# A change to a kernel

A Trainium2 kernel in raw Bass. Each change is traced through the code before it is run; then its result is given, and at the end why.

## The inputs

From the reference program:

~~~python
D_MODEL = 1024
BATCH = 1
SEQ = 256
DEPTH = 1
DEC_BATCH = 1
DEC_SEQ = 64
PAST_LEN = 128
CHUNK = 64
A_HEADS = 8
A_DK = 128
A_DV = 128
D_A = A_HEADS * A_DK
D_B = D_MODEL // 2
CONV_K = 31
N_EXPERTS = 16
N_GROUPS = 4
EXP_PER_GROUP = N_EXPERTS // N_GROUPS
TOP_K = 2
D_FF = D_MODEL
MASK_SCORE = -1.0e4
N_IN = 4 * D_A + 2 * D_B + 2 * D_MODEL
SPLITS = [D_A, 2 * D_A, 3 * D_A, 4 * D_A, 4 * D_A + D_B, 4 * D_A + 2 * D_B,
          4 * D_A + 2 * D_B + D_MODEL]
DN_ALPHA = (2 * DEPTH) ** 0.25
DN_BETA = (8 * DEPTH) ** -0.25
LN_EPS = 1e-5
kernel_name = "hgrn2_conformer_gated_moe_stream_step"
_drawn_inputs = setup_inputs
def setup_inputs(seed: int = 0) -> dict:
    key = jax.random.key(seed)
    ks = jax.random.split(key, 32)
    n = lambda i, s: jax.random.normal(ks[i], s, jnp.float32)
    return {
        "x_prompt": n(0, (BATCH, SEQ, D_MODEL)),
        "x_sample": n(1, (DEC_BATCH, DEC_SEQ, D_MODEL)),
        "state_hgrn": 0.3 * n(2, (DEPTH, DEC_BATCH, A_HEADS, A_DK, A_DV)),
        "state_conv": 0.5 * n(3, (DEPTH, DEC_BATCH, CONV_K - 1, D_B)),
        "ln_in_g": 1.0 + 0.05 * n(4, (D_MODEL,)),
        "ln_in_b": 0.05 * n(5, (D_MODEL,)),
        "w_in": n(6, (DEPTH, D_MODEL, N_IN)) * D_MODEL ** -0.5,
        "lb_logits": 0.5 * n(7, (DEPTH, D_A)),
        "hg_norm_g": 1.0 + 0.05 * n(8, (DEPTH, A_DV)),
        "w_o_a": n(9, (DEPTH, D_A, D_MODEL)) * (D_A ** -0.5 * DN_BETA),
        "conv_w": n(10, (DEPTH, CONV_K, D_B)) * CONV_K ** -0.5,
        "conv_b": 0.02 * n(11, (DEPTH, D_B)),
        "cn_g": 1.0 + 0.05 * n(12, (DEPTH, D_B)),
        "cn_b": 0.05 * n(13, (DEPTH, D_B)),
        "w_o_b": n(14, (DEPTH, D_B, D_MODEL)) * (D_B ** -0.5 * DN_BETA),
        "w_out": n(15, (DEPTH, D_MODEL, D_MODEL)) * (D_MODEL ** -0.5 * DN_BETA),
        "ln1_g": 1.0 + 0.05 * n(16, (DEPTH, D_MODEL)),
        "ln1_b": 0.05 * n(17, (DEPTH, D_MODEL)),
        "w_router": n(18, (D_MODEL, N_EXPERTS)) * D_MODEL ** -0.5,
        "router_bias": 0.01 * n(19, (N_EXPERTS,)),
        "w_gate_e": n(20, (DEPTH, N_EXPERTS, D_MODEL, D_FF)) * D_MODEL ** -0.5,
        "w_up_e": n(21, (DEPTH, N_EXPERTS, D_MODEL, D_FF)) * D_MODEL ** -0.5,
        "w_down_e": n(22, (DEPTH, N_EXPERTS, D_FF, D_MODEL)) * (D_FF ** -0.5 * DN_BETA),
        "ln2_g": 1.0 + 0.05 * n(23, (DEPTH, D_MODEL)),
        "ln2_b": 0.05 * n(24, (DEPTH, D_MODEL)),
    }
def setup_inputs(seed=0):
    import zlib
    import numpy as np
    out = dict(_drawn_inputs(seed))
    spreads = {}
    factors = {'state_hgrn': 6.875, 'hg_norm_g': 4.051, 'conv_b': 4.279, 'cn_g': 4.054, 'cn_b': 3.331}
    for name, (base, spread) in spreads.items():
        noise = np.random.default_rng([zlib.crc32(name.encode()), seed]).standard_normal(out[name].shape)
        drawn = base * np.exp(spread * noise) if base else spread * noise
        out[name] = __import__('jax').numpy.asarray(drawn.astype(out[name].dtype))
    for name, factor in factors.items():
        out[name] = (out[name] * factor).astype(out[name].dtype)
    return out
~~~

## The kernel

This version passes the check below. Parts that the changes do not touch are left out, as marked.

~~~python
from contextlib import ExitStack
import concourse.bass as bass
from concourse import mybir
F32 = mybir.dt.float32
BF16 = mybir.dt.bfloat16
I32 = mybir.dt.int32
ALU = mybir.AluOpType
ACT = mybir.ActivationFunctionType
AX_X = mybir.AxisListType.X
P = 128
D = 1024
KT = D // P
SEQ, DEC = 256, 64
T = SEQ + DEC
HEADS = 8
DB = 512
CT = DB // P
TAPS = 31
HALO = TAPS - 1
UW = HALO + SEQ + HALO + DEC
CW = UW - HALO
NE = 16
GR = 4
CAP = 64
PAIRS = NE // 2
ROUNDS = T // CAP
RING = 4
EPS = 1e-5
ALPHA = 2.0 ** 0.25
QSCALE = float(P) ** -0.5
MASK_SCORE = -1.0e4
TILES = [(0, 128), (128, 128), (256, 64)]
# ... lines 33 to 35 left out
COFF = {"ident": 0, "reset": 128, "tri": 128 + T, "i64": 256 + T, "i16": 320 + T, "i4": 336 + T}
CWID = 340 + T
Q0, F0, V0, G0, UA0, UB0, GA0, GB0 = 0, D, 2 * D, 3 * D, 4 * D, 4 * D + DB, 5 * D, 6 * D
# ... lines 39 to 43 left out
    for t0, _ in TILES:
# ... lines 45 to 55 left out
class Chain:
    def __init__(self, eng, sem, per=0):
        self.eng, self.sem, self.per, self.base, self.n = eng, sem, per, 0, 0
    def turn(self, i):
        self.base, self.n = (i * self.per if self.per else 0), 0
    def __call__(self, ins):
        self.n += 1
        ins.then_inc(self.sem, 1)
        self.eng.wait_ge(self.sem, self.base + self.n)
    def end(self):
        assert self.n == self.per, (self.n, self.per)
def signal(eng, ins, sem, value):
    ins.then_inc(sem, 1)
    eng.wait_ge(sem, value)
def build(nc, a, o):
    with ExitStack() as ctx:
        def sb(name, shape, dt=F32):
            return ctx.enter_context(nc.sbuf_tensor(name, shape, dt))
        def sem(name):
            return ctx.enter_context(nc.semaphore(name))
        ring = sb("ring", [P, RING, 2, 4, D])
        slots = ring[:, RING - 1].rearrange("p b k n -> p b (k n)")
        cst = sb("cst", [P, CWID])
        ones_t = sb("ones", [P, P])
        ones = ones_t[:, :]
# ... lines 81 to 90 left out
        stats = sb("stats", [P, 3, 2, 6])
        mv = sb("mv", [P, 3, 2])
        rstd3 = sb("rstd3", [P, 3])
# ... lines 94 to 96 left out
        ar = sb("ar", [P, AR])
        ps = ctx.enter_context(nc.psum_tensor("ps", [P, 8, 512], F32))
# ... lines 99 to 107 left out
        tri = cst[:, COFF["tri"]:COFF["tri"] + P]
        i64 = cst[:, COFF["i64"]:COFF["i64"] + CAP]
        i16 = cst[:, COFF["i16"]:COFF["i16"] + NE]
        i4 = cst[:, COFF["i4"]:COFF["i4"] + GR]
        x0f, gb0, rows_a, hrows_a, maskf = carve(0, 3 * D, 2 * D, DB, P, 8 * P)
        x0 = x0f.rearrange("p (t n) -> p t n", t=3)
        gb0 = gb0.rearrange("p (g n) -> p g n", g=2)
# ... lines 115 to 123 left out
        X = [ring[:, 0, b].rearrange("p k n -> p (k n)")[:, 0:XW] for b in range(2)]
        mTf, sgbf, sgtf, t12f, cnf, csq = carve(0, KT * T, KT * T, 2 * T, 2 * T, CT * T, CT * CW)
        gb1f, ncv = carve(7680, 2 * D, 2 * DB)
        crs = acc
        mT = mTf.rearrange("p (k n) -> p k n", k=KT)
        sgb = sgbf.rearrange("p (k n) -> p k n", k=KT)
        sgt = sgtf.rearrange("p (b n) -> p b n", b=2)
        t12 = t12f.rearrange("p (b n) -> p b n", b=2)
        cn = cnf.rearrange("p (c n) -> p c n", c=CT)
        csq = csq.rearrange("p (c n) -> p c n", c=CT)
        ncv = ncv.rearrange("p (s n) -> p s n", s=2)
        gb1 = gb1f.rearrange("p (g n) -> p g n", g=2)
        x1 = mid[:, 0:3 * D].rearrange("p (t n) -> p t n", t=3)
        g2 = mid[:, 3 * D:4 * D]
        x1T = xT
        b2, yaccf, wrt, rb, L16, S16, Z16, M16, N16, O1, O2, GT16, PS6, G3, G4, rt, cur, cnt, cnti, eXT, ehs, eh, ehT, eos, ePm, eGm, eGT = carve(
            0, D, 3 * D, KT * NE, NE, *[48] * 8, 72, 24, 24, 144, 18, 20, 4, KT * P, D, D, KT * P, D, 384, 384, 384)
        yacc = yaccf.rearrange("p (t n) -> p t n", t=3)
        eXT, ehT = (v.rearrange("p (k n) -> p k n", k=KT) for v in (eXT, ehT))
        ePm, eGm, eGT = (v.rearrange("p (t n) -> p t n", t=3) for v in (ePm, eGm, eGT))
        wrt = wrt.rearrange("p (k n) -> p k n", k=KT)
# ... lines 145 to 148 left out
        rt = rt.rearrange("p (w t n) -> p w t n", w=3, t=3)
        cur = cur.rearrange("p (w t e) -> p w t e", w=3, t=3)
        flag = cnti[:, 0:1].bitcast(I32)
        const_in, mask_in, rows_in, hrows_in, gb0_in = (sem(n) for n in ("const_in", "mask_in", "rows_in", "hrows_in", "gb0_in"))
        x_in = [sem(f"x_in{t}") for t in range(3)]
# ... lines 154 to 162 stand in the diff
        names = ("f_done q_done g_done v_done e_ready ls_ready w_ready k_ready b_ready dr_ready dl_ready kexp_ready E_ready q_sb gc_ready gx_ready sg_ready "
                 "eb_ready kde_ready xr_ready xl_ready a_done am_ready as_ready qeb_ready kdec_ready kT_done kT_sb s_done sa_sb o_done "
                 "osq_ready rms_done rstd_ready rstd_exp o_out so_ready so_stored hc_dve hp_dve hc_act hp_act hc_pool hp_pool ho_dve v_sb round")
        h = {n: sem(n) for n in names.split()}
        tailT_done, tail_sb, tail_stored = sem("tailT_done"), sem("tail_sb"), sem("tail_stored")
        cmean_done, cdiff_ready, csq_ready, cvar_done, crs_ready, cz_ready, cn_ready = (
# ... lines 169 to 182 stand in the diff
        w_in, w_oa, w_ob, w_out = a["w_in"][0], a["w_o_a"][0], a["w_o_b"][0], a["w_out"][0]
        w_in_k = w_in.rearrange("(k p) n -> p k n", p=P)
# ... lines 185 to 195 stand in the diff
        def bcast(v, n):
            return v.rearrange("(o n) -> o n", o=1).to_broadcast([P, n])
        @block.sync
        def _(sp):
            sp.dma_start(x0[:, 0, :], xp[0]).then_inc(x_in[0], 16)
            sp.dma_start(x0[:, 1, :], xp[1]).then_inc(x_in[1], 16)
            sp.dma_start(x0[0:DEC, 2, :], xs).then_inc(x_in[2], 16)
            sp.dma_start(cst[:, :], a["consts"]).then_inc(const_in, 16)
            sp.dma_start(gb0[:, 0, :], bcast(a["ln_in_g"], D)).then_inc(gb0_in, 16)
            sp.dma_start(gb0[:, 1, :], bcast(a["ln_in_b"], D)).then_inc(gb0_in, 16)
            sp.dma_start(rows_a[0:TAPS, :], a["conv_w"][0]).then_inc(rows_in, 16)
            sp.dma_start(rows_a[31:32, :], a["conv_b"]).then_inc(rows_in, 16)
            sp.dma_start(rows_a[32:33, :], a["cn_g"]).then_inc(rows_in, 16)
            sp.dma_start(rows_a[33:34, :], a["cn_b"]).then_inc(rows_in, 16)
            sp.dma_start(rows_a[34:64, :], a["state_conv"][0, 0]).then_inc(rows_in, 16)
            sp.dma_start(hrows_a[0:8, :], a["lb_logits"].rearrange("o (h n) -> (o h) n", h=8)).then_inc(hrows_in, 16)
            sp.dma_start(hrows_a[8:9, :], a["hg_norm_g"]).then_inc(hrows_in, 16)
# ... lines 213 to 222 stand in the diff
                    sp.dma_start(sh[:, b, s], cols(first, c)).then_inc(wh_in[b], 16)
            def load_state(i, b):
                sp.dma_start(hSst[:, b, :], a["state_hgrn"][0, 0, bass.ds(2 * i + b, 1)].rearrange("o p n -> (o p) n")).then_inc(st_in[b], 16)
            def load_tail(i, b):
                c = 2 * i + b
                sp.dma_start(stl[:, b, 0:8], cols(GA0, c)).then_inc(wt_in[b], 16)
                sp.dma_start(stl[:, b, 8:16], cols(GB0, c)).then_inc(wt_in[b], 16)
                sp.dma_start(stl[:, b, 16:24], w_oa_k[:, :, bass.ds(c * P, P)]).then_inc(wt_in[b], 16)
            for b in range(2):
                load_head(0, b)
# ... lines 233 to 238 stand in the diff
                    load_head(i, b)
                    sp.wait_ge(h["so_ready"], 2 * i + b - 1)
                    sp.wait_ge(h["o_done"], 2 * i + b - 1)
# ... lines 242 to 275 stand in the diff
            with sp.Fori(1, PAIRS // 2) as i:
                for g in range(12):
                    sp.wait_ge(e["group_used"], 12 * i + g - RING + 1)
                    load_group(i, g)
            sp.wait_ge(routed, 1)
            more = sp.value_load(flag[0:1, :], min_val=0, max_val=1)
            with sp.If(more != 0):
                with sp.Fori(1, ROUNDS) as r:
                    with sp.Fori(0, PAIRS // 2) as i:
                        for g in range(12):
                            sp.wait_ge(e["group_used"], 6 * PAIRS * r + 12 * i + g - RING + 1)
                            load_group(i, g)
        @block.tensor
        def _(pe):
            def mm(out, lhsT, rhs, start, stop):
                return pe.matmul(out, lhsT, rhs, start=start, stop=stop)
# ... lines 292 to 295 left out
            for c in range(CT):
                pe.transpose(ps[:, 7, c * 64:c * 64 + 64], rows_a[0:64, c * P:c * P + P], ident[0:64, 0:64])
            pe.transpose(ps[:, 7, 256:265], hrows_a[0:9, :], ident[0:9, 0:9]).then_inc(rowsT_done, 1)
            def to_features(src, ready, done, copied, banks):
                for t, (_, n) in enumerate(TILES):
                    pe.wait_ge(ready, t + 1)
                    for hf in range(2):
                        bank = banks[2 * t + hf]
                        if bank in banks[:2 * t + hf]:
                            pe.wait_ge(copied, banks.index(bank) + 1)
                        for k in range(4):
                            last = pe.transpose(ps[:, bank, k * P:k * P + n], src[0:n, t, (4 * hf + k) * P:(4 * hf + k + 1) * P], ident[0:n, 0:n])
                        last.then_inc(done, 1)
            to_features(x0, x0_ready, x0T_done, x0T_sb, X0_BANKS)
            def project(bank, w):
                for k in range(KT):
                    last = mm(ps[:, bank, 0:T], w[:, k, :], xT[:, k, :], k == 0, k == KT - 1)
                return last
            pe.wait_ge(x0T_sb, 6)
            def cur_f(i, b, first):
# ... lines 316 to 318 left out
                project(0, sh[:, b, 0]).then_inc(h["f_done"], 1)
            def cur_q(i, b, first, after_rms):
# ... lines 321 to 324 left out
                project(1, sh[:, b, 1]).then_inc(h["q_done"], 1)
            def cur_g(i, b, first):
                if not first:
                    pe.wait_ge(h["sg_ready"], 2 * i + b)
                project(2, sh[:, b, 2]).then_inc(h["g_done"], 1)
            def cur_v(i, b, first):
                if not first:
                    pe.wait_ge(h["v_sb"], 2 * i + b)
                for t, (t0, n) in enumerate(TILES):
                    for k in range(KT):
                        last = mm(ps[0:n, 3, t * P:t * P + P], xT[:, k, t0:t0 + n], sh[:, b, 3, k, :], k == 0, k == KT - 1)
                last.then_inc(h["v_done"], 1)
            def levels(i, b, t, first):
                t0, n = TILES[t]
# ... lines 339 to 343 left out
                for lv in range(8):
# ... lines 345 to 352 left out
                    last = mm(ps[0:n, 4 + lv // 4, (lv % 4) * P:(lv % 4) * P + n], lo, ro, True, True)
                last.then_inc(h["a_done"], 1)
            def prev_kT(i, b, first):
# ... lines 356 to 358 left out
                for t, (t0, n) in enumerate(TILES):
                    last = pe.transpose(ps[0:n, 7, t * P:t * P + P], hkde[:, t0:t0 + n], ident)
                last.then_inc(h["kT_done"], 1)
            def prev_states(i, b):
# ... lines 363 to 365 left out
                for t, (t0, n) in enumerate(TILES):
                    last = mm(ps[:, 7, t * P:t * P + P], hkT[0:n, t, :], hV[0:n, t, :], True, True)
                last.then_inc(h["s_done"], 1)
            def prev_out(i, b, first):
# ... lines 370 to 379 left out
                mm(ps[:, 6, 256:320], hSst[:, b, :], hqeb[:, 256:320], True, False)
                pe.wait_ge(h["as_ready"], 3 * n1 + 3)
                mm(ps[:, 6, 256:320], hV[0:64, 2, :], hAS[0:64, 2, 0:64], False, True).then_inc(h["o_done"], 1)
            def rms(i, b):
# ... lines 384 to 386 left out
                mm(ps[:, 1, 0:T], ones, hosq, True, True).then_inc(h["rms_done"], 1)
# ... lines 388 to 408 left out
            last_rms = False
            head_turn((0, 0), None, None, first=True)
            head_turn((0, 1), (0, 0), None, first_prev=True)
            with pe.Fori(1, 4) as i:
# ... lines 413 to 423 stand in the diff
            prev_kT(3, 1, False)
            levels(3, 1, 2, False)
            prev_states(3, 1)
            pe.wait_ge(h["rstd_ready"], 7)
# ... lines 428 to 434 left out
            mm(ps[:, 4, 0:T], ones, hosq, True, True).then_inc(h["rms_done"], 1)
# ... lines 436 to 439 left out
            def tail(i, b, first):
# ... lines 441 to 443 left out
                for s, src in enumerate((xT, xT, oT)):
                    if first and s == 2 and b == 0:
                        pe.wait_ge(u_ready, 4)
                    for k in range(KT):
                        last = mm(ps[:, 3 * b + s, 0:T], stl[:, b, 8 * s + k, :], src[:, k, :], k == 0, k == KT - 1)
                last.then_inc(t_done, 1)
# ... lines 450 to 455 left out
            for c in range(CT):
                last = mm(ps[:, 6, 0:CW], ones, cT[:, c, :], c == 0, c == CT - 1)
            last.then_inc(cmean_done, 1)
            tail(3, 0, False)
            pe.wait_ge(csq_ready, 1)
            for c in range(CT):
                last = mm(ps[:, 7, 0:CW], ones, csq[:, c, :], c == 0, c == CT - 1)
            last.then_inc(cvar_done, 1)
            tail(3, 1, False)
            pe.wait_ge(crs_ready, 1)
            for s in range(2):
                for c in range(CT):
                    last = pe.transpose(ps[0:HALO, 6 + s, c * P:c * P + P], utail[:, c, s, :], ident)
# ... lines 469 to 491 stand in the diff
                    if b == 1:
                        last.then_inc(mix_done, 1)
            to_features(x1, x1_ready, x1T_done, x1T_sb, X1_BANKS)
            pe.wait_ge(x1T_sb, 6)
            pe.wait_ge(wrt_in, 16)
            for t, (t0, n) in enumerate(TILES):
                for k in range(KT):
                    last = mm(ps[0:n, 4, t * NE:t * NE + NE], x1T[:, k, t0:t0 + n], wrt[:, k, :], k == 0, k == KT - 1)
            last.then_inc(logit_done, 1)
# ... lines 501 to 507 stand in the diff
            def both(bank, lhs, g):
                for kk in range(4):
                    k = 4 * (g % 2) + kk
                    for hf in range(2):
                        for m in range(2):
                            last = mm(ps[64 * m:64 * m + 64, bank + hf, :], lhs[:, k, 64 * m:64 * m + 64], ring[:, g % RING, m, kk, hf * 512:hf * 512 + 512],
                                      k == 0, k == KT - 1)
                return last
            def group(g, i):
                pe.wait_ge(group_in[g % RING], 32 * (12 // RING) * i + 32 * (g // RING) + 32)
            def expert_pair(i, b, first):
                n = 2 * i + b
                pe.wait_ge(e["pick_ready"], n + 1)
                if not first:
                    pe.wait_ge(e["y_added"], 6 * n)
                for k in range(KT):
# ... lines 524 to 529 stand in the diff
                pe.wait_ge(e["eXT_a"], n + 1)
                pe.wait_ge(e["eXT_b"], n + 1)
                for g in range(6 * b, 6 * b + 4):
                    group(g, i)
                    both(0 if g < 6 * b + 2 else 2, eXT, g).then_inc(e["group_used"], 1)
                pe.wait_ge(e["eh_ready"], n + 1)
                for k in range(KT):
                    last = pe.transpose(ps[:, 4 + k // 4, (k % 4) * P:(k % 4) * P + P], eh[:, k * P:k * P + P], ident)
                last.then_inc(e["ehT_done"], 1)
                pe.wait_ge(e["ehT_a"], n + 1)
                pe.wait_ge(e["ehT_b"], n + 1)
                pe.wait_ge(e["eGT_sb"], n + 1)
                for g in range(6 * b + 4, 6 * b + 6):
                    group(g, i)
                    both(6, ehT, g).then_inc(e["group_used"], 1)
                pe.wait_ge(e["eos_ready"], n + 1)
                for t, (_, c) in enumerate(TILES):
                    for hf in range(2):
                        j = 2 * t + hf
                        if j >= 4:
                            pe.wait_ge(e["y_added"], 6 * n + j - 3)
                        mm(ps[0:c, 2 + j % 4, :], eGT[:, t, 0:c], eos[:, hf * 512:hf * 512 + 512], True, True).then_inc(e["y_done"], 1)
# ... lines 552 to 563 left out
        def _(act):
            step = Chain(act, act_step)
# ... lines 566 to 573 left out
            def copy_features(dst, done, copied, banks):
                for t, (t0, n) in enumerate(TILES):
                    for hf in range(2):
                        act.wait_ge(done, 2 * t + hf + 1)
                        src = ps[:, banks[2 * t + hf], :].rearrange("p (k n) -> p k n", k=4)[:, :, 0:n]
# ... lines 579 to 625 left out
            def tile_exp(i, b, first):
# ... lines 627 to 631 left out
                for t, (t0, c) in enumerate(TILES):
                    last = act.activation(hkde[:, t0:t0 + c], hb[:, t0:t0 + c], ACT.Exp, scale=-1.0, bias=hb[:, t0 + c - 1:t0 + c])
# ... lines 634 to 697 left out
            def conv_gate(i, b):
                n = 2 * i + b
                act.wait_ge(u_done, n + 1)
# ... lines 701 to 709 left out
            def tail(i, b, first=False):
                n = 2 * i + b
                act.wait_ge(t_done, n + 1)
# ... lines 713 to 715 left out
                dst = sgb[:, bass.ds(n, 1), :].rearrange("p o n -> p (o n)")
                signal(act, act.activation(dst, ps[:, 3 * b + 1, 0:T], ACT.Sigmoid), sgt_ready, 2 * n + 2)
# ... lines 718 to 726 left out
            act.wait_ge(cvar_done, 1)
            step(act.activation(crs, ps[:, 7, 0:CW], ACT.Ln, bias=eps1[:, :], scale=1.0 / DB))
            signal(act, act.activation(crs, crs, ACT.Exp, scale=-0.5), crs_ready, 1)
            act.wait_ge(cz_ready, 1)
            for c in range(CT):
                for s, (dst, src) in enumerate(((slice(0, SEQ), slice(0, SEQ)), (slice(SEQ, T), slice(SEQ + HALO, CW)))):
                    signal(act, act.activation(cn[:, c, dst], cT[:, c, src], ACT.Silu, scale=vt[:, c, 32:33], bias=vt[:, c, 33:34]), cn_ready, 2 * c + s + 1)
            tail(3, 1)
            act.wait_ge(tailT_done, 1)
            for s in range(2):
# ... lines 737 to 751 stand in the diff
                act.wait_ge(e["eGT_done"], n + 1)
                signal(act, act.activation(eGT[:, :, :].rearrange("p t n -> p (t n)")[:, 0:T], ps[:, 6, 0:T], ACT.Copy), e["eGT_sb"], n + 1)
                act.wait_ge(e["group_used"], 6 * n + 2)
                signal(act, act.activation(ehs, ps[:, 0:2, :].rearrange("p b n -> p (b n)"), ACT.Silu), e["silu_ready"], n + 1)
                act.wait_ge(e["ehT_done"], n + 1)
                signal(act, act.activation(ehT[:, 0:4, :], ps[:, 4, :].rearrange("p (k n) -> p k n", k=4), ACT.Copy), e["ehT_a"], n + 1)
                act.wait_ge(e["group_used"], 6 * n + 6)
                signal(act, act.activation(eos, ps[:, 6:8, :].rearrange("p b n -> p (b n)"), ACT.Copy), e["eos_ready"], n + 1)
# ... lines 760 to 766 left out
            rstd_of(var2, rstd2, step)
            act.wait_ge(tail_stored, 32)
            act.wait_ge(h["so_stored"], 256)
            for t, (t0, c) in enumerate(TILES):
                act.wait_ge(y_ready, t + 1)
                dst = o["y_prompt"][0, t0:t0 + c] if t < 2 else o["y_sample"][0]
                act.dma_start(dst, yacc[0:c, t, :]).then_inc(y_stored, 16)
            act.wait_ge(y_stored, 48)
        @block.gpsimd
        def _(pool):
            cc = Chain(pool, h["hc_pool"], 12)
            pc = Chain(pool, h["hp_pool"], 6)
            def key_decay(i, b):
# ... lines 780 to 782 left out
                for lv, hs in enumerate(LV):
# ... lines 784 to 786 left out
                    ins = pool.tensor_tensor(xv, bv[:, :, hs - 1:hs].to_broadcast([P, w // (2 * hs), hs]), bv[:, :, 0:hs], ALU.subtract)
# ... lines 788 to 790 left out
            def key_side(i, b):
# ... lines 792 to 794 left out
                for lv, hs in enumerate(LV):
# ... lines 796 to 798 left out
                    ins = pool.tensor_tensor(xv, xv, kv, ALU.mult)
# ... lines 800 to 803 left out
            def level_sums(i, b, tiles, first):
# ... lines 805 to 807 left out
                for t in tiles:
# ... lines 809 to 815 left out
                    pc(pool.tensor_tensor(am[:, lo:lo + left, 0:w], am[:, lo:lo + left, 0:w], am[:, lo + 4:lo + 4 + left, 0:w], ALU.add))
                    rest = 2
                    pc(pool.tensor_tensor(am[:, lo:lo + rest, 0:w], am[:, lo:lo + rest, 0:w], am[:, lo + 2:lo + 2 + rest, 0:w], ALU.add))
                    signal(pool, pool.tensor_tensor(hAS[0:w, t, 0:w], am[:, lo, 0:w], am[:, lo + 1, 0:w], ALU.add), h["as_ready"], 3 * n + t + 1)
# ... lines 820 to 839 left out
        def _(dve):
            step = Chain(dve, dve_step)
            step(dve.memset(one1[:, :], 1.0))
            step(dve.memset(eps1[:, :], EPS))
            step(dve.memset(mv[:, :, :], 1.0))
            step(dve.memset(ones, 1.0))
            signal(dve, dve.memset(uc[:, :, 0:HALO], 0.0), setup_done, 1)
# ... lines 847 to 856 stand in the diff
                ins = dve.bn_aggr(mv[0:n, t, :], stats[0:n, t, :, :].rearrange("p s n -> p (s n)"))
# ... lines 858 to 865 stand in the diff
            step(dve.tensor_copy(vt[:, :, :].rearrange("p c n -> p (c n)"), ps[:, 7, 0:256]))
            step(dve.tensor_copy(hv[:, :], ps[:, 7, 256:265]))
            step(dve.tensor_tensor(lb[:, :], hv[:, 0:8], hv[:, 0:8], ALU.subtract))
            signal(dve, dve.tensor_scalar(olb[:, :], lb[:, :], -1.0, 1.0, ALU.mult, ALU.add), params_ready, 1)
            dve.wait_ge(x0T_done, 6)
            cc = Chain(dve, h["hc_dve"], 15)
            pc = Chain(dve, h["hp_dve"], 1)
            def forget_in(i, b, first):
# ... lines 874 to 876 left out
                cc(dve.scalar_tensor_tensor(hls, ps[:, 0, 0:T], 0.0, he, ALU.min, ALU.subtract))
                if not first:
                    dve.wait_ge(h["a_done"], 3 * n - 3)
                signal(dve, dve.tensor_tensor(hk[:, b, :], hls, ps[:, 0, 0:T], ALU.subtract), h["ls_ready"], n + 1)
                cc(dve.tensor_tensor(hls, hls, hw, ALU.add))
# ... lines 882 to 884 left out
                signal(dve, dve.tensor_tensor_scan(hb, reset, hls, 0.0, ALU.mult, ALU.add), h["b_ready"], n + 1)
            def level_decay(i, b):
                n = 2 * i + b
                for lv, hs in enumerate(LV):
# ... lines 889 to 891 left out
                    ins = dve.tensor_tensor(xv[:, :, hs:2 * hs], bv[:, :, hs:2 * hs], bv[:, :, hs - 1:hs].to_broadcast([P, w // (2 * hs), hs]), ALU.subtract)
                    if lv < 6:
                        cc(ins)
                signal(dve, ins, h["dr_ready"], n + 1)
# ... lines 896 to 907 left out
            def query_side(i, b):
# ... lines 909 to 911 left out
                for lv, hs in enumerate(LV):
# ... lines 913 to 915 left out
                    ins = dve.tensor_tensor(xv, xv, qv, ALU.mult)
# ... lines 917 to 1021 left out
            step(dve.tensor_scalar(crs, ps[:, 6, 0:CW], 1.0 / DB, None, ALU.mult))
            for c in range(CT):
                ins = dve.tensor_tensor(cT[:, c, :], cT[:, c, :], crs, ALU.subtract)
                if c < CT - 1:
                    step(ins)
            signal(dve, ins, cdiff_ready, 1)
            tail(3, 0)
            dve.wait_ge(crs_ready, 1)
            for c in range(CT):
                ins = dve.tensor_tensor(cT[:, c, :], cT[:, c, :], crs, ALU.mult)
                if c < CT - 1:
                    step(ins)
            signal(dve, ins, cz_ready, 1)
            tail(3, 1)
            step(dve.tensor_scalar(alI, ident, ALPHA, None, ALU.mult))
            bc = Chain(dve, mb_step)
            for d in range(KT):
                dve.wait_ge(yb_done, d + 1)
                bc(dve.tensor_tensor(t12[:, d % 2, :], ps[:, (1, 2, 4, 5)[d % 4], 0:T], sgb[:, d, :], ALU.mult))
                signal(dve, dve.tensor_tensor(mT[:, d, :], mT[:, d, :], t12[:, d % 2, :], ALU.add), mb_ready, d + 1)
            def stats1(t, n):
                dve.wait_ge(mix_done, t + 1)
# ... lines 1044 to 1060 stand in the diff
                rs(dve.tensor_copy(L16[0:n, t, :], ps[0:n, 4, t * NE:t * NE + NE]))
            mx = cnt[:, 0:3]
            w3 = [P, 3, NE]
            def b3(v):
                return v.rearrange("p (t o) -> p t o", o=1).to_broadcast(w3)
            def bi(v):
                return v.rearrange("p (o n) -> p o n", o=1).to_broadcast(w3)
            rs(dve.tensor_reduce(mx, L16, AX_X, ALU.max))
            signal(dve, dve.tensor_tensor(L16, L16, b3(mx), ALU.subtract), lmax_ready, 1)
            dve.wait_ge(lexp_ready, 1)
            rs(dve.tensor_reduce(mx, L16, AX_X, ALU.add))
            rs(dve.reciprocal(mx, mx))
            rs(dve.tensor_tensor(S16, L16, b3(mx), ALU.mult))
            dve.wait_ge(rb_in, 16)
            rs(dve.tensor_tensor(Z16, S16, bi(rb), ALU.add))
            zg = Z16.rearrange("p t (g s) -> p (t g) s", g=GR)
            rs(dve.tensor_tensor(PS6[:, :, 0:3], zg[:, :, 0:3], zg[:, :, 1:4], ALU.add))
            rs(dve.tensor_tensor(PS6[:, :, 3:5], zg[:, :, 0:2], zg[:, :, 2:4], ALU.add))
            rs(dve.tensor_tensor(PS6[:, :, 5:6], zg[:, :, 0:1], zg[:, :, 3:4], ALU.add))
            gsc, gone = G3[:, 0:3, :], G3[:, 3:6, :]
            rs(dve.tensor_reduce(gsc.rearrange("p t g -> p (t g)"), PS6, AX_X, ALU.max))
            def first_best(score, one, idx, n, work):
# ... lines 1083 to 1085 left out
                rs(dve.tensor_reduce(mx, score, AX_X, ALU.max))
                rs(dve.tensor_tensor(one, score, bb(mx), ALU.is_equal))
                rs(dve.tensor_scalar(work, one, -1.0e3, 1.0e3, ALU.mult, ALU.add))
                rs(dve.tensor_tensor(work, work, ib, ALU.add))
                rs(dve.tensor_reduce(mx, work, AX_X, ALU.min))
                rs(dve.tensor_tensor(one, work, bb(mx), ALU.is_equal))
            first_best(gsc, gone, i4, GR, G4[:, 0:3, :])
            def by_group(v):
                return v.rearrange("p t (g o) -> p (t g) o", o=1).to_broadcast([P, 3 * GR, NE // GR])
            mg = M16.rearrange("p t (g s) -> p (t g) s", g=GR)
            rs(dve.tensor_tensor(mg, zg, by_group(gone), ALU.mult))
            rs(dve.tensor_scalar(G4[:, 0:3, :], gone, -MASK_SCORE, MASK_SCORE, ALU.mult, ALU.add))
            rs(dve.tensor_tensor(mg, mg, by_group(G4[:, 0:3, :]), ALU.add))
            first_best(M16, O1, i16, NE, N16)
            rs(dve.scalar_tensor_tensor(M16, O1, -1.0e9, M16, ALU.mult, ALU.add))
            first_best(M16, O2, i16, NE, N16)
            rs(dve.tensor_tensor(O1, O1, O2, ALU.add))
            rs(dve.tensor_tensor(GT16, O1, S16, ALU.mult))
            rs(dve.tensor_reduce(mx, GT16, AX_X, ALU.add))
            rs(dve.reciprocal(mx, mx))
            rs(dve.tensor_tensor(rt[:, 2], GT16, b3(mx), ALU.mult))
            rs(dve.memset(O1[64:128, 2, :], 0.0))
            rs(dve.memset(rt[64:128, 2, 2, :], 0.0))
            signal(dve, dve.tensor_copy(rt[:, 1], O1), chosen, 1)
            dve.wait_ge(pos_done, 1)
            rs(dve.tensor_copy(rt[:, 0], ps[:, 5, 0:3 * NE].rearrange("p (t n) -> p t n", t=3)))
# ... lines 1112 to 1130 stand in the diff
                dve.wait_ge(e["eXT_done"], n + 1)
                signal(dve, dve.tensor_copy(eXT[:, 4:8, :], ps[:, 5, :].rearrange("p (k n) -> p k n", k=4)), e["eXT_b"], n + 1)
                dve.wait_ge(e["group_used"], 6 * n + 4)
                dve.wait_ge(e["silu_ready"], n + 1)
                signal(dve, dve.tensor_tensor(eh, ehs, ps[:, 2:4, :].rearrange("p b n -> p (b n)"), ALU.mult), e["eh_ready"], n + 1)
                dve.wait_ge(e["ehT_done"], n + 1)
                signal(dve, dve.tensor_copy(ehT[:, 4:8, :], ps[:, 5, :].rearrange("p (k n) -> p k n", k=4)), e["ehT_b"], n + 1)
                for t, (_, c) in enumerate(TILES):
                    for hf in range(2):
                        j = 2 * t + hf
# ... lines 1141 to 1146 stand in the diff
            with dve.If(more != 0):
                with dve.Fori(1, ROUNDS) as r:
                    dve.tensor_scalar(rt[:, 0], rt[:, 0], float(-CAP), None, ALU.add).then_inc(h["round"], 1)
                    with dve.Fori(0, PAIRS) as p:
# ... lines 1151 to 1165 stand in the diff
_OUTS = [("y_prompt", (1, SEQ, D)), ("y_sample", (1, DEC, D)), ("new_hgrn_prompt", (1, 1, HEADS, P, P)), ("new_conv_prompt", (1, 1, HALO, DB)),
         ("new_hgrn_sample", (1, 1, HEADS, P, P)), ("new_conv_sample", (1, 1, HALO, DB))]
def kernel(**inputs):
    import numpy as _np
    import concourse.bacc as _bacc
# ... lines 1171 to 1182 left out
    return tuple(r.results[0][f"out_{name}"] for name, _ in _OUTS)
~~~

## The check

Each version is built for the chip and then run in the instruction-level simulator with its race detector on. The run must end, and the outputs must be finite and agree with the reference within bounds. A version can fail by a data race, a semaphore race, a deadlock, NaN or inf, wrong values, a read of memory that it has not written, or a refusal by the build. The simulator fills memory that was never written with NaN and refuses most reads of bytes that still belong to an earlier tile.

## Change 1, to the kernel above

~~~diff
--- before.py
+++ after.py
@@ -154,9 +154,9 @@
         setup_done, dve_step, act_step = sem("setup_done"), sem("dve_step"), sem("act_step")
         var0, rstd0, x0_ready, x0T_done, x0T_sb = (sem(n) for n in ("var0", "rstd0", "x0_ready", "x0T_done", "x0T_sb"))
         rowsT_done, params_ready = sem("rowsT_done"), sem("params_ready")
-        wu_in = [sem(f"wu_in{b}") for b in range(2)]
+        wu_in = [sem(f"wu_in{c}") for c in range(CT)]
         u_done, sgu_ready, u_ready, conv_done, conv_step = (sem(n) for n in ("u_done", "sgu_ready", "u_ready", "conv_done", "conv_step"))
-        wb_in = [sem(f"wb_in{b}") for b in range(2)]
+        wb_in = sem("wb_in")
         yb_done, mb_ready, mb_step = sem("yb_done"), sem("mb_ready"), sem("mb_step")
         wh_in = [sem(f"wh_in{b}") for b in range(2)]
         st_in = [sem(f"st_in{b}") for b in range(2)]
@@ -169,14 +169,14 @@
             sem(n) for n in ("cmean_done", "cdiff_ready", "csq_ready", "cvar_done", "crs_ready", "cz_ready", "cn_ready"))
         wt_in = [sem(f"wt_in{b}") for b in range(2)]
         t_done, sgt_ready, m_ready, m_step = (sem(n) for n in ("t_done", "sgt_ready", "m_ready", "m_step"))
-        wo_in = [sem(f"wo_in{b}") for b in range(2)]
+        wo_in = sem("wo_in")
         gb1_in, gb2_in, wrt_in, rb_in = (sem(n) for n in ("gb1_in", "gb2_in", "wrt_in", "rb_in"))
         mix_done, var1, rstd1, x1_ready, x1T_done, x1T_sb = (sem(n) for n in ("mix_done", "var1", "rstd1", "x1_ready", "x1T_done", "x1T_sb"))
-        mix_tile, var1t = sem("mix_tile"), sem("var1t")
+        yacc_ready = sem("yacc_ready")
         logit_done, route_step, lmax_ready, lexp_ready, chosen, pos_done, routed = (
             sem(n) for n in ("logit_done", "route_step", "lmax_ready", "lexp_ready", "chosen", "pos_done", "routed"))
         group_in = [sem(f"group_in{g}") for g in range(RING)]
-        names = ("group_used pick_ready eXT_done eXT_a eXT_b eGT_done eGT_sb gate_done up_done silu_ready eh_ready ehT_done ehT_a ehT_b "
+        names = ("group_used pick_ready gpick_ready eXT_done eXT_a eXT_b eGT_done eGT_sb gate_done up_done silu_ready eh_ready ehT_done ehT_a ehT_b "
                  "down_done eos_ready y_done y_added e_dve e_act")
         e = {n: sem(n) for n in names.split()}
         var2, rstd2, y_ready, y_stored, norm_step, norm_act = (sem(n) for n in ("var2", "rstd2", "y_ready", "y_stored", "norm_step", "norm_act"))
@@ -185,11 +185,11 @@
         w_oa_k = w_oa.rearrange("(k p) n -> p k n", p=P)
         w_ob_k = w_ob.rearrange("(k p) n -> p k n", p=P)
         w_out_k = w_out.rearrange("(k p) n -> p k n", p=P)
-        su = slots[:, :, 0:2048].rearrange("p b (s k n) -> p b s k n", s=2, k=KT)
+        su = ring[:, 1].rearrange("p b k n -> p (b k n)").rearrange("p (c s k n) -> p c s k n", c=CT, s=2, k=KT)
         sh = slots[:, :, :].rearrange("p b (s k n) -> p b s k n", s=4, k=KT)
-        sob = slots[:, :, 0:2048].rearrange("p b (k n) -> p b k n", n=DB)
+        sob = ring[:, 2, 0]
         stl = slots[:, :, 0:24 * P].rearrange("p b (k n) -> p b k n", n=P)
-        so = slots[:, :, :].rearrange("p b (k n) -> p b k n", n=D)
+        so = ring[:, 1].rearrange("p b k n -> p (b k) n")
         xp = a["x_prompt"][0].rearrange("(t p) n -> t p n", p=P)
         xs = a["x_sample"][0]
         block = ctx.enter_context(nc.Block())
@@ -213,10 +213,9 @@
             sp.dma_start(maskf, a["masks"]).then_inc(mask_in, 16)
             def cols(first, c):
                 return w_in_k[:, :, bass.ds(first + c * P, P)]
-            def load_u(i, b):
-                c = 2 * i + b
-                sp.dma_start(su[:, b, 0], cols(UA0, c)).then_inc(wu_in[b], 16)
-                sp.dma_start(su[:, b, 1], cols(UB0, c)).then_inc(wu_in[b], 16)
+            def load_u(c):
+                sp.dma_start(su[:, c, 0], cols(UA0, c)).then_inc(wu_in[c], 16)
+                sp.dma_start(su[:, c, 1], cols(UB0, c)).then_inc(wu_in[c], 16)
             def load_head(i, b):
                 c = 2 * i + b
                 for s, first in enumerate((F0, Q0, G0, V0)):
@@ -233,6 +232,9 @@
             sp.wait_ge(x0T_done, 6)
             for b in range(2):
                 load_state(0, b)
+            for c in range(CT):
+                load_u(c)
+            sp.dma_start(sob, w_ob_k).then_inc(wb_in, 16)
             with sp.Fori(1, 4) as i:
                 for b in range(2):
                     sp.wait_ge(h["v_done"], 2 * i + b - 1)
@@ -242,34 +244,34 @@
                     load_state(i, b)
             for b in range(2):
                 sp.wait_ge(h["v_done"], 7 + b)
-                load_u(0, b)
-            for b in range(2):
-                sp.wait_ge(u_done, b + 1)
-                load_u(1, b)
-            for b in range(2):
-                sp.wait_ge(u_done, 3 + b)
                 load_tail(0, b)
+            sp.wait_ge(u_done, 4)
+            sp.dma_start(so, w_out_k).then_inc(wo_in, 16)
             with sp.Fori(1, 4) as i:
                 for b in range(2):
                     sp.wait_ge(t_done, 2 * i + b - 1)
                     load_tail(i, b)
-            for b in range(2):
-                sp.wait_ge(t_done, 7 + b)
-                sp.dma_start(sob[:, b], w_ob_k[:, :, b * DB:b * DB + DB]).then_inc(wb_in[b], 16)
-            for b in range(2):
-                sp.wait_ge(yb_done, 4 * b + 4)
-                sp.dma_start(so[:, b], w_out_k[:, 4 * b:4 * b + 4, :]).then_inc(wo_in[b], 16)
+            sp.wait_ge(cvar_done, 1)
             sp.dma_start(gb1[:, 0, :], bcast(a["ln1_g"][0], D)).then_inc(gb1_in, 16)
             sp.dma_start(gb1[:, 1, :], bcast(a["ln1_b"][0], D)).then_inc(gb1_in, 16)
+            sp.wait_ge(cn_ready, 8)
+            sp.dma_start(g2, bcast(a["ln2_g"][0], D)).then_inc(gb2_in, 16)
             wg, wu, wd = (a[n][0].rearrange("e (s k p) n -> s p e k n", p=P, s=2) for n in ("w_gate_e", "w_up_e", "w_down_e"))
             def load_group(i, g):
                 src = (wg, wu, wd)[g % 6 // 2][g % 2]
                 for m in range(2):
                     sp.dma_start(ring[:, g % RING, m], src[:, bass.ds(4 * i + 2 * (g // 6) + m, 1)].rearrange("p o k n -> p (o k) n")).then_inc(group_in[g % RING], 16)
-            for g in range(RING - 1):
-                load_group(0, g)
+            load_group(0, 0)
+            sp.wait_ge(t_done, 8)
+            load_group(0, 3)
+            sp.wait_ge(yb_done, 8)
+            load_group(0, 2)
+            sp.wait_ge(mb_ready, 8)
+            sp.dma_start(wrt, a["w_router"].rearrange("(k p) n -> p k n", p=P)).then_inc(wrt_in, 16)
+            sp.dma_start(rb, bcast(a["router_bias"], NE)).then_inc(rb_in, 16)
             sp.wait_ge(mix_done, 3)
-            load_group(0, 3)
+            load_group(0, 1)
+            sp.dma_start(b2, bcast(a["ln2_b"][0], D)).then_inc(gb2_in, 16)
             for g in range(RING, 12):
                 sp.wait_ge(e["group_used"], g - RING + 1)
                 load_group(0, g)
@@ -413,11 +415,11 @@
                 head_turn((i, 0), (i - 1, 1), (i - 1, 0))
                 head_turn((i, 1), (i, 0), (i - 1, 1))
             def conv_proj(i, b):
-                pe.wait_ge(wu_in[b], i * 32 + 32)
+                pe.wait_ge(wu_in[2 * i + b], 32)
                 if i:
                     pe.wait_ge(u_ready, b + 1)
-                project(2 * b, su[:, b, 0])
-                project(2 * b + 1, su[:, b, 1]).then_inc(u_done, 1)
+                project(2 * b, su[:, 2 * i + b, 0])
+                project(2 * b + 1, su[:, 2 * i + b, 1]).then_inc(u_done, 1)
             rms(3, 0)
             levels(3, 1, 0, False)
             levels(3, 1, 1, False)
@@ -469,23 +471,22 @@
             last.then_inc(tailT_done, 1)
             pe.wait_ge(m_ready, 7)
             pe.wait_ge(cn_ready, 8)
+            pe.wait_ge(wb_in, 16)
             for d in range(KT):
-                if d % 4 == 0:
-                    pe.wait_ge(wb_in[d // 4], 16)
                 if d == 2:
                     pe.wait_ge(m_ready, 8)
                 if d >= 4:
                     pe.wait_ge(mb_ready, d - 3)
                 for k in range(CT):
-                    last = mm(ps[:, (1, 2, 4, 5)[d % 4], 0:T], sob[:, d // 4, k, (d % 4) * P:(d % 4) * P + P], cn[:, k, :], k == 0, k == CT - 1)
+                    last = mm(ps[:, (1, 2, 4, 5)[d % 4], 0:T], sob[:, k, d * P:d * P + P], cn[:, k, :], k == 0, k == CT - 1)
                 last.then_inc(yb_done, 1)
             pe.wait_ge(mb_ready, 8)
+            pe.wait_ge(wo_in, 16)
             for b in range(2):
-                pe.wait_ge(wo_in[b], 16)
                 for t, (t0, n) in enumerate(TILES):
                     for k in range(4 * b, 4 * b + 4):
                         for hf in range(2):
-                            last = mm(ps[0:n, 2 * t + hf, :], mT[:, k, t0:t0 + n], so[:, b, k % 4, hf * 512:hf * 512 + 512], k == 0, k == KT - 1)
+                            last = mm(ps[0:n, 2 * t + hf, :], mT[:, k, t0:t0 + n], so[:, k, hf * 512:hf * 512 + 512], k == 0, k == KT - 1)
                         if k == 0:
                             for kk in range(KT):
                                 mm(ps[0:n, 2 * t + kk // 4, (kk % 4) * P:(kk % 4) * P + P], xT[:, kk, t0:t0 + n], alI, False, False)
@@ -501,7 +502,7 @@
             pe.wait_ge(chosen, 1)
             for t in range(3):
                 for s in range(t + 1):
-                    mm(ps[:, 5, t * NE:t * NE + NE], tri if s == t else ones, rt[:, 1, s, :], s == 0, s == t)
+                    last = mm(ps[:, 5, t * NE:t * NE + NE], tri if s == t else ones, rt[:, 1, s, :], s == 0, s == t)
             for s in range(3):
                 last = mm(ps[:, 5, 3 * NE:4 * NE], ones, rt[:, 1, s, :], s == 0, s == 2)
             last.then_inc(pos_done, 1)
@@ -524,6 +525,7 @@
                     for t, (_, c) in enumerate(TILES):
                         last = mm(ps[:, 4 + k // 4, (k % 4) * P:(k % 4) * P + P], x1[0:c, t, k * P:k * P + P], ePm[0:c, t, :], t == 0, t == 2)
                 last.then_inc(e["eXT_done"], 1)
+                pe.wait_ge(e["gpick_ready"], n + 1)
                 for t, (_, c) in enumerate(TILES):
                     last = pe.transpose(ps[:, 6, t * P:t * P + c], eGm[0:c, t, :], ident[0:c, 0:c])
                 last.then_inc(e["eGT_done"], 1)
@@ -737,15 +739,13 @@
                 signal(act, act.activation(ncv[0:HALO, s, :], ps[0:HALO, 6 + s, :], ACT.Copy), tail_sb, s + 1)
                 act.dma_start(o[("new_conv_prompt", "new_conv_sample")[s]][0, 0], ncv[0:HALO, s, :]).then_inc(tail_stored, 16)
             act.preload_act_table_set("natural_log_exp_and_others")
-            act.wait_ge(mix_done, 3)
-            act.dma_start(g2, bcast(a["ln2_g"][0], D)).then_inc(gb2_in, 16)
-            act.dma_start(b2, bcast(a["ln2_b"][0], D)).then_inc(gb2_in, 16)
-            act.dma_start(wrt, a["w_router"].rearrange("(k p) n -> p k n", p=P)).then_inc(wrt_in, 16)
-            act.dma_start(rb, bcast(a["router_bias"], NE)).then_inc(rb_in, 16)
             rstd_of(var1, rstd1, step)
             copy_features(x1T, x1T_done, x1T_sb, X1_BANKS)
             act.wait_ge(lmax_ready, 1)
             signal(act, act.activation(L16, L16, ACT.Exp), lexp_ready, 1)
+            act.wait_ge(x1_ready, 3)
+            for t, (_, n) in enumerate(TILES):
+                signal(act, act.activation(yacc[0:n, t, :], x1[0:n, t, :], ACT.Copy, scale=ALPHA), yacc_ready, t + 1)
             def expert_pair(n, first):
                 act.wait_ge(e["eXT_done"], n + 1)
                 signal(act, act.activation(eXT[:, 0:4, :], ps[:, 4, :].rearrange("p (k n) -> p k n", k=4), ACT.Copy), e["eXT_a"], n + 1)
@@ -847,10 +847,10 @@
             def norm_stats(halves, t, n, ch):
                 for hf in range(2):
                     ch(dve.bn_stats(stats[0:n, t, hf, :], halves[hf]))
-            def norm_apply(dst, src, t, n, g, b, ready, ch):
-                ch(dve.tensor_scalar(dst, src, mv[0:n, t, 0:1], rstd3[0:n, t:t + 1], ALU.subtract, ALU.mult))
-                ch(dve.tensor_tensor(dst, dst, g, ALU.mult))
-                signal(dve, dve.tensor_tensor(dst, dst, b, ALU.add), ready, t + 1)
+            def norm_apply(dst, src, t, n, g, b, rstd, ready, ch):
+                ch(dve.scalar_tensor_tensor(dst, src, mv[0:n, t, 0:1], g, ALU.subtract, ALU.mult))
+                dve.wait_ge(rstd, t + 1)
+                signal(dve, dve.scalar_tensor_tensor(dst, dst, rstd3[0:n, t:t + 1], b, ALU.mult, ALU.add), ready, t + 1)
             for t, (_, n) in enumerate(TILES):
                 dve.wait_ge(x_in[t], 16)
                 norm_stats([x0[0:n, t, 0:512], x0[0:n, t, 512:1024]], t, n, step)
@@ -858,8 +858,7 @@
                 signal(dve, ins, var0, t + 1)
             dve.wait_ge(gb0_in, 32)
             for t, (_, n) in enumerate(TILES):
-                dve.wait_ge(rstd0, t + 1)
-                norm_apply(x0[0:n, t, :], x0[0:n, t, :], t, n, gb0[0:n, 0, :], gb0[0:n, 1, :], x0_ready, step)
+                norm_apply(x0[0:n, t, :], x0[0:n, t, :], t, n, gb0[0:n, 0, :], gb0[0:n, 1, :], rstd0, x0_ready, step)
             dve.wait_ge(mask_in, 16)
             step(dve.tensor_copy(mask[:, :, :].rearrange("p l n -> p (l n)"), maskf))
             dve.wait_ge(rowsT_done, 1)
@@ -1044,17 +1043,15 @@
                 norm_stats([ps[0:n, 2 * t, :], ps[0:n, 2 * t + 1, :]], t, n, step)
                 signal(dve, dve.bn_aggr(mv[0:n, t, :], stats[0:n, t, :, :].rearrange("p s n -> p (s n)")), var1, t + 1)
             def apply1(t, n):
-                dve.wait_ge(rstd1, t + 1)
-                norm_apply(x1[0:n, t, :], ps[0:n, 2 * t:2 * t + 2, :].rearrange("p b n -> p (b n)"), t, n, gb1[0:n, 0, :], gb1[0:n, 1, :], x1_ready, step)
+                norm_apply(x1[0:n, t, :], ps[0:n, 2 * t:2 * t + 2, :].rearrange("p b n -> p (b n)"), t, n, gb1[0:n, 0, :], gb1[0:n, 1, :], rstd1, x1_ready, step)
             dve.wait_ge(gb1_in, 32)
             stats1(0, 128)
+            apply1(0, 128)
             stats1(1, 128)
-            apply1(0, 128)
+            apply1(1, 128)
             stats1(2, 64)
-            apply1(1, 128)
             apply1(2, 64)
             rs = Chain(dve, route_step)
-            rs(dve.memset(yacc[:, :, :], 0.0))
             rs(dve.memset(L16, 0.0))
             dve.wait_ge(logit_done, 1)
             for t, (_, n) in enumerate(TILES):
@@ -1112,19 +1109,20 @@
             rs(dve.tensor_reduce(cnt[:, 4:5], ps[:, 5, 3 * NE:4 * NE], AX_X, ALU.max))
             rs(dve.tensor_scalar(cnt[:, 5:6], cnt[:, 4:5], float(CAP), None, ALU.is_gt))
             signal(dve, dve.tensor_copy(flag, cnt[:, 5:6]), routed, 1)
-            ec = Chain(dve, e["e_dve"], 12)
+            ec = Chain(dve, e["e_dve"], 11)
             def picks(n, p):
                 ec.turn(n)
                 ec(dve.tensor_copy(cur, rt[:, :, :, bass.ds(2 * p, 2)]))
                 for t in range(3):
                     for m in range(2):
-                        ec(dve.tensor_scalar(ePm[:, t, 64 * m:64 * m + 64], i64, cur[:, 0, t, m:m + 1], cur[:, 1, t, m:m + 1], ALU.is_equal, ALU.mult))
+                        pick = ec if (t, m) != (2, 1) else lambda ins: signal(dve, ins, e["pick_ready"], n + 1)
+                        pick(dve.tensor_scalar(ePm[:, t, 64 * m:64 * m + 64], i64, cur[:, 0, t, m:m + 1], cur[:, 1, t, m:m + 1], ALU.is_equal, ALU.mult))
                 for t in range(3):
                     for m in range(2):
                         ins = dve.tensor_scalar(eGm[:, t, 64 * m:64 * m + 64], i64, cur[:, 0, t, m:m + 1], cur[:, 2, t, m:m + 1], ALU.is_equal, ALU.mult)
                         if (t, m) != (2, 1):
                             ec(ins)
-                signal(dve, ins, e["pick_ready"], n + 1)
+                signal(dve, ins, e["gpick_ready"], n + 1)
                 ec.end()
             def expert_pair(n, p):
                 picks(n, p)
@@ -1141,6 +1139,7 @@
                         dve.wait_ge(e["y_done"], 6 * n + j + 1)
                         yv = yacc[0:c, t, hf * 512:hf * 512 + 512]
                         signal(dve, dve.tensor_tensor(yv, yv, ps[0:c, 2 + j % 4, :], ALU.add), e["y_added"], 6 * n + j + 1)
+            dve.wait_ge(yacc_ready, 3)
             with dve.Fori(0, PAIRS) as p:
                 expert_pair(p, p)
             more = dve.value_load(flag[0:1, :], min_val=0, max_val=1)
@@ -1151,15 +1150,18 @@
                         dve.wait_ge(h["round"], r)
                         expert_pair(PAIRS * r + p, p)
             ns = Chain(dve, norm_step)
-            for t, (_, n) in enumerate(TILES):
-                ns(dve.scalar_tensor_tensor(yacc[0:n, t, :], x1[0:n, t, :], ALPHA, yacc[0:n, t, :], ALU.mult, ALU.add))
+            def stats2(t, n):
                 norm_stats([yacc[0:n, t, 0:512], yacc[0:n, t, 512:1024]], t, n, ns)
-                ins = dve.bn_aggr(mv[0:n, t, :], stats[0:n, t, :, :].rearrange("p s n -> p (s n)"))
-                signal(dve, ins, var2, t + 1)
+                signal(dve, dve.bn_aggr(mv[0:n, t, :], stats[0:n, t, :, :].rearrange("p s n -> p (s n)")), var2, t + 1)
+            def apply2(t, n):
+                norm_apply(yacc[0:n, t, :], yacc[0:n, t, :], t, n, g2[0:n, :], b2[0:n, :], rstd2, y_ready, ns)
             dve.wait_ge(gb2_in, 32)
-            for t, (_, n) in enumerate(TILES):
-                dve.wait_ge(rstd2, t + 1)
-                norm_apply(yacc[0:n, t, :], yacc[0:n, t, :], t, n, g2[0:n, :], b2[0:n, :], y_ready, ns)
+            stats2(0, 128)
+            apply2(0, 128)
+            stats2(1, 128)
+            apply2(1, 128)
+            stats2(2, 64)
+            apply2(2, 64)
 _INS = ["x_prompt", "x_sample", "state_hgrn", "state_conv", "ln_in_g", "ln_in_b", "w_in", "lb_logits", "hg_norm_g", "w_o_a",
         "conv_w", "conv_b", "cn_g", "cn_b", "w_o_b", "w_out", "ln1_g", "ln1_b", "w_router", "router_bias", "w_gate_e",
         "w_up_e", "w_down_e", "ln2_g", "ln2_b"]
~~~

### Trace

1. Hunks in order.
- Semaphores: `wu_in` one per c, `wb_in` and `wo_in` single, new `yacc_ready` and `gpick_ready`; `mix_tile`, `var1t` dropped.
- Views: `su` and `so` move to `ring[:, 1]`, `sob` to `ring[:, 2, 0]`.
- SP: `load_u(c)` and `sob` load before the head loop; tail loads follow `v_done`; `so` after `u_done` 4; `gb1`, `g2`, `wrt`, `rb` get new waits, `b2` stays behind `mix_done` 3; groups load in order 0, 3, 2, 1.
- PE: `conv_proj`, yb and mix use the new views; wait on `gpick_ready`.
- ACT: four DMAs and `wait_ge(mix_done, 3)` removed; `yacc = ALPHA * x1` added.
- DVE: `norm_apply` in two ops, stats/apply reordered, `yacc` memset removed, `ec` count 11, final norm split.

2. Shapes. One ring slot holds 2*4*1024 = 8192 floats. `su` is 4*2*8*128 = 8192. `sob` is [P,4,1024], matching `w_ob_k` (512 rows, k=4). `so` is [P,8,1024], matching `w_out_k`. Indices `sob[:, k, d*P..]` and `so[:, k, ..]` stay in range.

3. Do the early loads into slots 1 and 2 hit live data? The printed users of the ring before the experts are `X = ring[:, 0, b]` and `slots = ring[:, 3]`. Other views of slots 1 and 2, if any, lie in lines left out (99-107, 115-123). No printed clash.

4. Slot 1 sequence: `su` is read by `project` up to `u_done` 4; `so` is loaded after `sp.wait_ge(u_done, 4)`, an increment attached to the last matmul, and matmuls complete in program order per the Trainium skill, "PSUM — Partial Sum Buffer". `so` is read by mix; `load_group(0, 1)` follows `mix_done` 3. Waits: `wu_in[c]` 32 from two DMAs, `wo_in` 16. Slot 1 is closed by those two waits.

5. Slot 3: `load_tail(0, b)` overwrites `sh[:, b]` after `v_done` 7+b, the wait the old `load_u(0, b)` used on the same bytes. Is there a cycle? SP waits `u_done` 4, which needs `wu_in` (already issued), `u_ready` from the conv gate and the head work ahead of it on PE, whose loads SP has already issued; tail matmuls wait on `u_ready` 4 anyway. Loop i=1 waits `t_done` 1, 2; i=3 waits 5, 6. `load_group(0, 3)` follows `t_done` 8, the last read of `stl`. `load_group(0, 2)` follows `yb_done` 8, the last read of `sob`.

6. `load_group(0, 0)` writes slot 0 (`X`). It now follows `cvar_done` 1 and `cn_ready` 8. PE raises `cvar_done` after all `levels` matmuls and `tail(3, 0)`, which reads `oT`, so the head work on `X` is finished. Group counts: each `group_in[g]` still receives 32 per group, and slot reuse for g≥4 keeps `group_used`. PE reaches `cvar_done` after `tail(3, 0)`, whose weights SP issued before that wait; no cycle.

7. `gb1 = carve(7680, 2*D, ...)` covers ar floats 7680..9727. The second carve gives mT 0..2559, sgb 2560..5119, sgt 5120..5759, t12 5760..6399, cn 6400..7679, csq 7680..9079 (CW = 380-30 = 350, 4*350 = 1400). So `gb1` overlays `csq`. Its last reader is the `ones, csq` matmul that raises `cvar_done`; `sp.wait_ge(cvar_done, 1)` covers it, and the writer precedes through `csq_ready`. `ncv` starts at 9728, clear of `gb1`.

8. `g2 = mid[:, 3072:4096]`, now loaded after `cn_ready` 8 instead of `mix_done` 3. What else lives in `mid` earlier is in lines left out. The wait fits `cT` (last read by the Silu raising `cn_ready` 8). At that moment `tail(3, 1)` on ACT/DVE, the `oT` matmuls of `tail(3, 1)` and the `utail` transposes are not covered by it. Whether `oT` (2560 floats) or `utail` reaches 3072 cannot be seen; the question stays open on the printed lines.

9. Third carve offsets: b2 0..1023, yacc 1024..4095, wrt 4096..4223, rb 4224..4239, L16 from 4240. `wrt` and `rb` overlay `sgb` (chunk d=4 spans 3840..4159, d=5 4160..4479). The last reads of `sgb` are the DVE `t12 = ps * sgb[:, d]`, chained before `mb_ready` d+1; SP waits `mb_ready` 8. The ACT writes of `sgb` precede those reads. `mT` ends at 2559, untouched. `b2` overlays `mT`, read by mix, and follows `mix_done` 3. Both orders hold.

10. `gb2_in` reaches 32 only after `g2` and `b2`; the DVE waits 32. `wrt_in` 16 and `rb_in` 16 waits remain on PE and DVE.

11. `yacc` write on ACT: covers 1024..4095, overlaying `mT` and `sgb`; `x1_ready` 3 follows `stats1(2)` with `mix_done` 3, so both are dead. It ends at 4095, below `wrt`. Rows 64..127 of tile 2 are no longer written; readers use `yacc[0:c, t]` with c=64 in the add, `stats2`, `apply2` and the store. `dve.wait_ge(yacc_ready, 3)` precedes the first add. ACT order: after `lexp_ready`, before the expert copies; DVE routing needs nothing from ACT past `lexp_ready`. Neighbouring ACT ops are each signalled. The sum ALPHA*x1 + experts is unchanged. With the ACT wait on `mix_done` removed, `rstd_of(var1)` presumably waits on `var1` (body left out).

12. `norm_apply`: (src - mean)*g, then *rstd + b, equal to the old formula. Operands: one PSUM tensor input in `apply1`, `g` and the scalar in SBUF starting at partition 0. New order stats(0), apply(0), stats(1): DVE waits `rstd` t+1 after signalling `var` t+1 only. If `rstd_of` handles tile t after `var` t+1, no cycle; the old order already waited `rstd1` 1 before `var1` 3, and `rstd1` 2 after `var1` 3, and `rstd1` 1 after `var1` 2. The new order needs `rstd1` 1 after `var1` 1 alone; the per-tile counts suggest a per-tile loop, but the body is left out. ACT's read of `mv[:, t]` variance runs beside DVE's read of the mean and the write of `mv[:, t+1]`, which comes only after `rstd` t+1. PSUM: `apply1(0)` reads banks 0,1 while PE writes 2..5 for later tiles; bank 0,1 writes ended at `mix_done` 1.

13. `ec` count: 1 copy + 5 ePm + 5 eGm = 11, matching `per=11`. `pick_ready` and `gpick_ready` reach n+1 once per pair. Overwrite of `ePm`/`eGm` for n+1: DVE has waited `y_done` 6n+6, which follows the gathers and transposes on PE. The sixth `ePm` op is signalled and waited, so the chain stays ordered. Semaphore count changes by +2 -1 -1 -1 +1 = 0.

14. Weighing. Every moved load whose aliases are printed has a covering wait, counts agree, and arithmetic is unchanged. The open points, `g2` in `mid`, slots 1 and 2 during the heads and `rstd_of`, rest on omitted lines and show no fault in print. The riskiest visible access is the `wrt`/`rb` load over `sgb`, closed by `sp.wait_ge(mb_ready, 8)`. The forecast is a pass, with a data race as the likeliest alternative.

Verdict before the run: it passes the check (chance of passing: 66 in 100).

### Result

The version failed with a data race.

~~~text
RaceCondition: Single-core race (core 0)
WRITE(ar) without proper synchronization with prior op READ(ar) that updates tail_stored to 16, but this WRITE only waited on tail_stored >= 0. The prior op is SDMA packets on HWDGE queue of Activation (qActDynamicHW) engines 0,1,2,3,4,5,6,7,8,9,10,11,12,13,14 (#16 on engine 0).
Prior Instruction I-3121 : ACT DMACopy wait:S[tail_sb]>=1 out=[dt.float32@out_new_conv_prompt_set:[[512, 30], [1, 512]]] in=[dt.float32@ar_set+9728:[[11950, 30], [1, 512]]] queue=qActDynamicHW mode=Copy oob_is_err=True cce_op=AluOpType.bypass single_packet=False ant_dge_precooked=True  update:S[tail_stored]+=16
Current Instruction I-4698 : DVE TensorScalarPtr wait:S[e_dve]>=R[DVE_tmp_4695] out=[dt.float32@ar_set+10050:[[11950, 128], [1, 64]]] in=[dt.float32@cst_set+576:[[660, 128], [1, 64]], dt.float32@ar_set+4888:[[11950, 128], [1, 1]], dt.float32@ar_set+4894:[[11950, 128], [1, 1]]] op0=AluOpType.is_equal reverse0=False op1=AluOpType.mult reverse1=False apply_transpose=False is_tensor_scalar_addr=False is_scalar_tensor_tensor=False is_tensor_tensor_scan=False negate_second_output=False  update:S[e_dve]++1
~~~

## Trying a fix

The tail store that takes `tail_stored` to 16 reads `ncv` at `ar` 9728, stride 11950; the current DVE write at 10050 is `ePm`, which waits only on `e_dve`. Recounted, `ncv` covers 9728..10751; the third carve puts `eos` at 9026..10049, `ePm` at 10050..10433 and `eGm` at 10434..10817, so all three overlap it. Before the change, ACT issued `wrt` behind both stores. Within a ring, a later packet's write follows an earlier packet's read, so PE's `wrt_in` wait, then `logit_done`, ordered DVE. Moving those loads to SP removed that order; ACT waits `tail_stored` only at the end. DVE must wait for 32, both stores, before the first `picks`. `eGm` follows there, and `eos` follows through `pick_ready` and PE, so one wait covers all three.

~~~diff
--- before.py
+++ after.py
@@ -1141,4 +1141,5 @@
                         signal(dve, dve.tensor_tensor(yv, yv, ps[0:c, 2 + j % 4, :], ALU.add), e["y_added"], 6 * n + j + 1)
             dve.wait_ge(yacc_ready, 3)
+            dve.wait_ge(tail_stored, 32)
             with dve.Fori(0, PAIRS) as p:
                 expert_pair(p, p)
~~~

Both stores add 16, so 32 means that every read of `ncv` has ended before `ePm`, `eGm` or `eos` is written. ACT issues the stores before the routing work that DVE has already waited for, so no cycle arises, and no semaphore is added. The remaining risk is a fault that the first one hid: the last head stores counted by `so_stored`, whose staging is not printed, or the rewritten final norm. A pass is likely. Chance of passing: 84 in 100.

The patched version passed the check.

The pass confirms that waiting for both stores closes the race, without running the patched version on a chip. This is a cure, and each store needs it: `ePm` alone overlaps both halves of `ncv`, while `eos` overlaps only the first and `eGm` only the second. "DVE must wait for 32" is too strong: the same wait on ACT before its `yacc_ready` signals would reach DVE through `dve.wait_ge(yacc_ready, 3)`.

## Why change 1 failed

The Trainium skill, "DMA: Bandwidth & Descriptors", says that within one queue of one engine an earlier descriptor has finished reading once a later one completes. Its engine-count rule spreads a 128-partition load over all 16 engines, so `wrt` and `rb` each covered the stores' engines; `dve.wait_ge(rb_in, 16)` was a second path. On a chip nothing orders the pair either: a late store would send pick values into the conv outputs (not run).

The trace in hindsight. Step 7 closed with "`ncv` starts at 9728, clear of `gb1`" and never asked who reuses those bytes later. Step 9 stopped the third carve at "L16 from 4240", short of the three tiles that overlap `ncv`.

Step 10 noted that "`wrt_in` 16 and `rb_in` 16 waits remain" without asking what they still ordered once the loads had left ACT. Step 13 tested `ePm`/`eGm` for the overwrite at n+1, not for the first write over earlier data. Step 14 weighed what the moved loads overwrite, not what their completion had ordered, so its forecast of a pass was wrong.

Step 5's "on the same bytes" is false, though it did not decide the run: in each bank the old `load_u(0, b)` wrote 2048 floats and `load_tail(0, b)` writes 3072. The `v_done` wait still covers them, since the head loop reloads all of `sh[:, b]` behind such a wait.

The offsets and counts in steps 7, 9 and 13 recount correctly. The `g2` load left open in step 8 stands unchanged in the patched version, which passed.

To carry over. When a DMA is taken off an issuing queue, or moved ahead on it, list the earlier DMAs on that queue whose reads its completion wait also covered. Then add up every overlay of those source bytes to the end and find what still orders those reads before each later write. If nothing does, add a wait, for example on the earlier DMAs' own semaphore.
